# A change to a kernel

A Trainium2 kernel in raw Bass for eight cores. Each change is traced through the code before it is run; then its result is given, and at the end why.

## The inputs

From the reference program:

~~~python
D_MODEL = 2048
BATCH = 8
SEQ = 2048
DEPTH = 1
HEAD_DIM = 64
MIX_WIDTH = D_MODEL
DIFF_WIDTH = MIX_WIDTH // 2
DIFF_HEADS = DIFF_WIDTH // (2 * HEAD_DIM)
SWA_WIDTH = MIX_WIDTH - DIFF_WIDTH
SWA_Q_HEADS = SWA_WIDTH // HEAD_DIM
SWA_KV_HEADS = SWA_Q_HEADS // 4
SWA_GROUP = SWA_Q_HEADS // SWA_KV_HEADS
WINDOW = 128
Q_BLOCK = 128
D_FF = -(-8 * D_MODEL // (3 * 256)) * 256
RMS_EPS = 1e-5
DIFF_Q_COLS = DIFF_HEADS * 2 * HEAD_DIM
DIFF_K_COLS = DIFF_HEADS * 2 * HEAD_DIM
DIFF_V_COLS = DIFF_HEADS * 2 * HEAD_DIM
SWA_Q_COLS = SWA_Q_HEADS * HEAD_DIM
SWA_K_COLS = SWA_KV_HEADS * HEAD_DIM
SWA_V_COLS = SWA_KV_HEADS * HEAD_DIM
IN_COLS = DIFF_Q_COLS + DIFF_K_COLS + DIFF_V_COLS + SWA_Q_COLS + SWA_K_COLS + SWA_V_COLS
def setup_inputs(seed: int = 0) -> dict:
    key = jax.random.key(seed)
    ks = jax.random.split(key, 16)
    f32 = jnp.float32
    nrm = lambda k, shape, s: jax.random.normal(k, shape, f32) * s
    return {
        "x": nrm(ks[0], (BATCH, SEQ, D_MODEL), 1.0),
        "attn_norm_w": 1.0 + nrm(ks[1], (DEPTH, D_MODEL), 0.02),
        "w_in": nrm(ks[2], (DEPTH, D_MODEL, IN_COLS), D_MODEL ** -0.5),
        "lambda_q1": nrm(ks[3], (DEPTH, HEAD_DIM), 0.1),
        "lambda_k1": nrm(ks[4], (DEPTH, HEAD_DIM), 0.1),
        "lambda_q2": nrm(ks[5], (DEPTH, HEAD_DIM), 0.1),
        "lambda_k2": nrm(ks[6], (DEPTH, HEAD_DIM), 0.1),
        "subln_w": 1.0 + nrm(ks[7], (DEPTH, 2 * HEAD_DIM), 0.02),
        "sinks": nrm(ks[8], (DEPTH, SWA_Q_HEADS), 0.5),
        "w_out": nrm(ks[9], (DEPTH, MIX_WIDTH, D_MODEL), MIX_WIDTH ** -0.5),
        "ffn_norm_w": 1.0 + nrm(ks[10], (DEPTH, D_MODEL), 0.02),
        "w_gate": nrm(ks[11], (DEPTH, D_MODEL, D_FF), D_MODEL ** -0.5),
        "w_up": nrm(ks[12], (DEPTH, D_MODEL, D_FF), D_MODEL ** -0.5),
        "w_down": nrm(ks[13], (DEPTH, D_FF, D_MODEL), D_FF ** -0.5),
        "final_norm_w": 1.0 + nrm(ks[14], (D_MODEL,), 0.02),
    }
~~~

## The kernel

This version passes the check below. Parts that the changes do not touch are left out, as marked.

~~~python
import math
from dataclasses import dataclass, field
import numpy as np
import concourse.bass as bass
import concourse.mybir as mybir
from concourse.bass_utils import run_bass_kernel_spmd
F32 = mybir.dt.float32
BF16 = mybir.dt.bfloat16
AF = mybir.ActivationFunctionType
ALU = mybir.AluOpType
AX = mybir.AxisListType
S = 2048
D = 2048
NK = 16
GT = 512
EPS = 1e-5
LAMBDA_INIT = 0.8 - 0.6 * math.exp(-0.3 * 0)
SLOPE_D = [2.0 ** (-8.0 * (h + 1) / 8) for h in range(8)]
SLOPE_S = [2.0 ** (-8.0 * (h + 1) / 16) for h in range(16)]
NSLOT = 5
# ... lines 21 to 26 stand in the diff
VBUF = [0, 0, 1, 1, 0, 0] + [1] * 8 + [0, 0]
VSET = {4: 2, 6: 4, 14: 3}
def heads_of(u):
# ... lines 30 to 32 left out
def qk_columns():
    cols = [np.arange(128) + h * 128 for h in range(8)]
# ... lines 35 to 41 left out
def v_columns():
    cols = [np.concatenate([np.arange(128) + 2048 + h * 128 for h in (a, a - 1)]) for a in (7, 5, 3, 1)]
# ... lines 44 to 52 left out
class Dense:
    kind: str
    a: int
    tg: int
    pieces: list
    unit: int = 0
    count: int = 16
    cost: float = 1.0
# ... lines 61 to 66 stand in the diff
    job: int
    mms: list
    exps: list
    blocks: list
    masks: list
# ... lines 72 to 114 left out
class Plan:
    def __init__(self):
        self.steps = []
        self.groups = []
        self.items = []
        self.jobs = []
        self.pieces = []
        self.piece_last = []
        self.slot = []
        self.slot_turn = []
        self.empty = {"q": 0, "k": 0, "v": 0, "x2": 0, "g": 0, "u": 0}
        self.banks = list(range(8))
        self.turn = 0
        self.rest = []
# ... lines 129 to 131 left out
    def step(self, *s):
        self.steps.append(s)
    def bank(self):
        b = self.banks[self.turn % len(self.banks)]
        self.turn += 1
        return b
    def piece(self, *p):
        self.pieces.append(p)
        self.piece_last.append(-1)
        r = len(self.pieces) - 1
        slot = r if r <= NSLOT else (r - 1) % NSLOT
        self.slot.append(slot)
        self.slot_turn.append(self.slot[:r].count(slot) + 1)
        return r
    def follower(self, r):
        return None if r == NSLOT else r + NSLOT + (1 if r < NSLOT else 0)
    def begin(self, grp):
        n = len(self.groups)
        self.groups.append(grp)
        grp.bank = self.bank()
        grp.first = any(self.piece_last[r] < 0 for r in grp.pieces)
        kind = {"o": "x2", "d": "x2"}.get(grp.kind, grp.kind)
        self.empty[kind] += 1
        grp.seq = self.empty[kind]
        for r in grp.pieces:
            self.piece_last[r] = n
        return n
# ... lines 159 to 174 left out
    def whole(self, grp, empty=True):
        n = self.begin(grp)
        self.step("mm", n, 0, grp.count)
        if empty:
            self.step("ev", n)
        self.release(n)
        return n
    def release(self, n):
        for r in self.groups[n].pieces:
            if r in self.final and self.final[r] == id(self.groups[n]):
                if self.follower(r) is not None:
                    self.step("ld", self.follower(r))
    def stretch(self, groups):
        assert not self.rest
        self.rest = groups
        for grp in groups:
            for r in grp.pieces:
                self.final[r] = id(grp)
    def fill(self, cost):
        self.owed += cost
        while self.rest and self.owed >= 0.5:
            grp = self.rest[0]
            if self.done == 0:
                self.current = self.begin(grp)
                self.turned = 0
            k = min(grp.count - self.done, max(1, int(self.owed / grp.cost + 0.5)))
            ripe = [t for t in self.transposes if t[0] > 0]
            if ripe and self.turned < 2:
                at = grp.count * (2 + self.turned) // 4
                if self.done < at:
                    k = min(k, at - self.done)
                else:
                    self.transposes.remove(ripe[0])
                    self.step("tr", ripe[0][1], self.other_bank(grp.bank))
                    self.turned += 1
            self.step("mm", self.current, self.done, self.done + k)
            self.owed -= k * grp.cost
            self.done += k
            if self.done == grp.count:
                self.rest.pop(0)
                self.done = 0
                self.step("ev", self.current)
                self.release(self.current)
                self.after_group()
    def other_bank(self, b):
        return self.bank() if len(self.banks) > 2 else 1 - b
    def all_transposes(self):
        for t in self.transposes:
            self.step("tr", t[1], self.bank())
        self.transposes = []
# ... lines 225 to 227 left out
    def flush(self):
        self.fill(1e6)
        self.owed = 0.0
# ... lines 231 to 287 left out
        for _ in range(3):
            self.fill(3)
            self.later()
    def build(self):
        self.final = {}
        self.owed = 0.0
        self.due = []
# ... lines 295 to 297 left out
        self.banks, self.turn = [0, 1], 0
# ... lines 299 to 305 left out
        kept = self.rest[-2:]
        self.rest = self.rest[:-2]
        self.run_jobs([(nu - 2, g) for g in range(4)] + [(nu - 1, 0), (nu - 1, 1)], 6)
        self.flush()
        self.rest = kept
# ... lines 311 to 317 left out
    def opening(self):
# ... lines 319 to 322 left out
        waiting = []
        for tg in range(4):
            gq, gk = Dense("q", UNITS[0][1], tg, [q]), Dense("k", 8 + UNITS[0][1], tg, [k])
            gv = [Dense("v", a, 2 * tg + i, v[a], 2 * a, count=32, cost=0.5) for a in range(2) for i in range(2)]
            if tg == 3:
                for grp in (gq, gk, gv[1], gv[3]):
# ... lines 329 to 352 stand in the diff
        while self.due:
            self.later()
# ... lines 355 to 388 stand in the diff
    def outproj_b(self):
# ... lines 390 to 396 stand in the diff
            self.fill(16)
            self.square_last()
            if n in (1, 2):
                self.step("S", 4 + n - 1, self.bank())
            if n in (3, 4):
                self.step("B", 4 + n - 3, self.bank())
            for _ in range(2):
                if n >= 4 and h2 and (h2[0][0] == 0 or n >= 5):
                    self.step("h2", *h2.pop(0))
            if n >= 3:
                self.step("xl", n + 5)
        self.sums_out()
        assert not h2
    def ffn(self, half):
# ... lines 411 to 417 stand in the diff
                self.step("rl", j)
        count = 0
        for t, (f0, f1) in enumerate(THIRDS):
            for f in range(f0, f1):
                for kind in ("g", "u"):
                    r = self.piece("w" + kind, f)
                    self.final[r] = 0
                    pair = [Dense(kind, f, tg, [r]) for tg in tgs]
                    self.final[r] = id(pair[1])
                    for grp in pair:
# ... lines 428 to 433 left out
                        if count > 6 and h2:
                            self.step("h2", *h2.pop(0))
                            if len(h2) >= 3:
                                self.step("rl", 32 - len(h2) + 2)
                        if count > 6 and fo:
# ... lines 439 to 473 stand in the diff
    plan = Plan()
    steps, groups, items, jobs, pieces = plan.steps, plan.groups, plan.items, plan.jobs, plan.pieces
    def din(name, shape):
        return nc.dram_tensor(name, shape, F32, kind="ExternalInput").ap()
    xT = din("xT", [D, S])
# ... lines 479 to 483 left out
    wd = din("wd", [16, 128, 44 * 128])
# ... lines 485 to 497 left out
    X2 = at("X2", [128, NK, 1024], F32, at_a)
    stage = [at(f"stage{i}", [128, NK, GT], F32, at_b + i * 32768) for i in range(2)]
    OB = at("OB", [128, NK, S], BF16, at_b)
# ... lines 501 to 508 left out
    sq_in = at("sq_in", [128, 3, GT], F32, at_c + 33280)
    acc_in = [at(f"acc_in{i}", [128, GT], F32, at_c + 39424 + i * 2048) for i in range(2)]
    sqr = at("sqr", [128, 2, GT], F32, at_c)
    sg = at("sg", [128, 2, GT], F32, at_c + 4096)
    act = at("act", [128, 15, 1024], BF16, at_c + 8192)
    XS = at("XS", [128, 8, GT], F32, at_c + 16384)
    RS = at("RS", [128, 3, GT], F32, at_c + 39424)
    rbc = at("rbc", [128, 4, GT], F32, at_e)
# ... lines 517 to 519 left out
    def const(name, shape, dt):
        n = 2 if dt == BF16 else 4
        for q in shape[1:]:
            n *= q
        t = at(name, shape, dt, place["at"])
        place["at"] += (n + 31) // 32 * 32
        return t
# ... lines 527 to 535 left out
    nw = par[:, 0:48].rearrange("p (a k) -> p a k", a=3)
    sinkbc = par[:, 48:64]
    sublnbc = par[:, 64:192]
    lam4 = par[:, 192:448].rearrange("p (a e) -> p a e", a=4)
    ones = const("ones", [128, 4], F32)
# ... lines 541 to 548 stand in the diff
    vq = const("vq", [128, 4], F32)
    rq = const("rq", [128, 4], F32)
    den = const("den", [128, 2, 4], F32)
    rden = const("rden", [128, 2, 4], F32)
    assert place["at"] <= 16481 + 212863, place["at"]
    ps = nc.alloc_psum_tensor("ps", [128, 8, GT], F32)
    def sem(name):
        return nc.alloc_semaphore(name)
    s_set_pool, s_set_dve, s_set_act = sem("s_set_pool"), sem("s_set_dve"), sem("s_set_act")
# ... lines 558 to 563 stand in the diff
    s_rl = [sem(f"s_rl{i}") for i in range(3)]
    s_st = [sem(f"s_st{d}") for d in range(NK)]
    s_sl = sem("s_sl")
    s_dg = sem("s_dg")
    s_qk = sem("s_qk")
    s_pv = sem("s_pv")
    s_tr = sem("s_tr")
    s_S, s_B = sem("s_S"), sem("s_B")
    s_sq = sem("s_sq")
    s_rb = sem("s_rb")
    s_vev = sem("s_vev")
# ... lines 575 to 586 left out
    s_x2 = sem("s_x2")
# ... lines 588 to 590 left out
    s_rs = sem("s_rs")
    s_rq = sem("s_rq")
    s_von = sem("s_von")
    exp_end, mk_end, diff_seq = [], [], {}
    ne = nm = 0
    for it in items:
        e = []
        for m in range(2):
            ne += len(it.exps)
            e.append(ne)
        exp_end.append(e)
        nm += 1 if it.masks else 0
        mk_end.append(nm)
# ... lines 604 to 610 stand in the diff
    for s in steps:
        if s[0] == "ev":
            grp = groups[s[1]]
            kind = {"k": "q", "d": "o"}.get(grp.kind, grp.kind)
            seq[kind] += 1
            grp.seq = seq[kind]
# ... lines 617 to 623 stand in the diff
    for i, it in enumerate(items):
        for (kt, q, col) in it.blocks:
# ... lines 626 to 636 left out
        return Vs[:, kt, 2 * u[1] + m, :]
    def pv_place(n, m, q):
# ... lines 639 to 646 stand in the diff
        s = plan.slot[r]
        return wr[:, s, :] if s < NSLOT else wx[:]
    def pe_program():
        freed = [None] * 8
        st = {"tr": 0, "x2": 0, "glu": 0, "third": -1}
        def take(b, sem_, value):
            if freed[b] is not None:
                PE.wait_ge(*freed[b])
            freed[b] = (sem_, value)
        def inputs(n, grp, i):
            if grp.kind == "q" and grp.unit == 0:
                PE.wait_ge(s_hT, grp.tg * 16 + i + 1)
            if grp.kind == "o" and i == 0 and grp.a == 0 and grp.tg % 2 == 0:
                PE.wait_ge(s_oT, st["tr"])
            if grp.kind == "g" and i == 0 and grp.a == 0:
                PE.wait_ge(s_h2, 16 * (grp.tg + 1) if grp.tg < 2 else 64)
            if grp.kind == "d" and i == 0 and st["third"] != (grp.tg // 2, grp.k0):
                PE.wait_ge(s_glu, st["glu"] - 2)
            if grp.kind == "d" and i == grp.count - 1 and st["third"] != (grp.tg // 2, grp.k0):
                PE.wait_ge(s_glu, st["glu"])
                st["third"] = (grp.tg // 2, grp.k0)
        def dense(n, a, b):
# ... lines 669 to 680 stand in the diff
                    ins = PE.matmul(out=ps[:, grp.bank, j * 256:(j + 1) * 256], lhsT=hT[:, k, t:t + 128],
                                    rhs=w[:, k % 8 * 256:(k % 8 + 1) * 256], start=(i == 0), stop=(k == 15),
                                    skip_group_check=True)
# ... lines 684 to 691 stand in the diff
                st["glu"] += 1
        def scores(i):
            it = items[i]
            n, g, first, last = jobs[it.job]
            u = UNITS[n]
            if it.first:
                PE.wait_ge(s_qke, max(qk_ready["q", q_row(u), g], qk_ready["k", k_row(u), g]))
            for m in range(2):
                take(score_bank(i, m), s_exp, exp_end[i][m])
            for x, (kt, q0, nq, col) in enumerate(it.mms):
                for m in range(2):
                    r = slice(m * 64, (m + 1) * 64)
                    c = (4 * g + q0) * 128
                    ins = PE.matmul(out=ps[:, score_bank(i, m), col:col + nq * 128],
# ... lines 706 to 709 left out
        def values(i):
            it = items[i]
            n, g, first, last = jobs[it.job]
# ... lines 713 to 724 left out
            for x, (kt, q, col) in enumerate(it.blocks):
                for m in range(2):
# ... lines 727 to 729 left out
                    ins = PE.matmul(out=ps[:, b, c:c + w], lhsT=pT[:, i % 3, m, col:col + 128], rhs=v,
# ... lines 731 to 733 left out
        def transposes(j, b):
# ... lines 735 to 737 left out
            if UNITS[n][0] == "d":
                PE.wait_ge(s_obf, diff_seq[j])
            else:
                PE.wait_ge(s_fr, j + 1)
            tp = ps[:, b, 0:256].bitcast(BF16)
            for q in range(4):
# ... lines 744 to 760 stand in the diff
            ins.then_inc(s_B, 1)
        PE.wait_ge(s_set_pool, 12)
        PE.wait_ge(s_von, 2)
        for s in steps:
            if s[0] == "mm":
# ... lines 766 to 776 left out
    def act_program():
        st = {"e": 0, "ring": 0, "tr": 0}
        def exps(i):
# ... lines 780 to 784 left out
            for m in range(2):
                ACT.wait_ge(s_qk, 2 * i + m + 1)
                for (col, nc_, b) in it.exps:
                    ACT.activation(out=pT[:, i % 3, m, col:col + nc_], in_=ps[:, score_bank(i, m), col:col + nc_],
                                   func=AF.Exp, scale=0.125, bias=bias[:, b[m]:b[m] + 1]).then_inc(s_exp, 1)
# ... lines 790 to 804 stand in the diff
            if grp.kind == "v":
                ACT.wait_ge(s_dg, n + 1)
                if grp.a < 2:
                    ACT.wait_ge(s_rs, grp.tg // 2 + 1)
                for j in range(2):
                    t = 2 * grp.tg + j
                    src = ps[:, grp.bank, j * 256:(j + 1) * 256]
                    if grp.a < 4:
                        dst, src = Vd[VBUF[grp.unit]][:, t, :, 0:128], src.rearrange("p (h e) -> p h e", h=2)
                    else:
                        dst, src = Vs[:, t, :, 0:64], src.rearrange("p (h e) -> p h e", h=4)
                    ins = ACT.activation(out=dst, in_=src, func=AF.Copy, scale=rst[:, t // 4, t % 4:t % 4 + 1])
# ... lines 817 to 823 left out
        def output(j, b):
            n, g, first, last = jobs[j]
# ... lines 826 to 836 left out
        for s in steps:
            if s[0] == "x":
                for k in range(8 * s[2], 8 * s[2] + 8):
                    if k % 4 == 0:
                        ACT.wait_ge(s_x[s[1] % 2][k // 4], 16 * (s[1] // 2 + 1))
# ... lines 842 to 844 left out
            elif s[0] == "qk":
                exps(s[1])
            elif s[0] == "ev":
                empty(s[1])
# ... lines 849 to 858 stand in the diff
                if sid in (4, 5):
                    ACT.wait_ge(s_qke, 104)
                elif sid in (6, 7):
                    ACT.wait_ge(s_h2, 32)
                elif sid in (8, 9):
# ... lines 864 to 870 stand in the diff
        sq_at = {}
        def chained(ins):
            ins.then_inc(s_dch, 1)
            st["dch"] += 1
        def add_square(sid, k):
            DVE.wait_ge(s_sq, sq_at[sid, k])
# ... lines 877 to 884 stand in the diff
            for k in range(8 * half, 8 * half + 8):
                if k % 4 == 0:
                    DVE.wait_ge(s_x[tg % 2][k // 4], 16 * (tg // 2 + 1))
                DVE.tensor_scalar(out=hT[:, k, tg * GT:(tg + 1) * GT], in0=stage[tg % 2][:, k, :],
                                  scalar1=nw[:, 0, k:k + 1], scalar2=None, op0=ALU.mult).then_inc(s_hT, 1)
                st["sq"] += 1
                sq_at[tg, k] = st["sq"]
                if k >= 2:
                    add_square(tg, k - 1)
            if half:
                add_square(tg, NK - 1)
        def empty(n):
# ... lines 897 to 903 stand in the diff
                DVE.wait_ge(s_dg, n + 1)
                dst = Qb[grp.unit % 2] if grp.kind == "q" else Kb[KBUF[grp.unit]]
                DVE.tensor_tensor(out=dst[:, grp.tg * GT:(grp.tg + 1) * GT], in0=src, in1=rbc[:, grp.tg, :],
                                  op=ALU.mult).then_inc(s_qke, 1)
            elif grp.kind == "u":
# ... lines 909 to 911 left out
                DVE.wait_ge(s_sil, grp.seq)
                DVE.wait_ge(s_dg, n + 1)
                f = grp.a - THIRDS[grp.a // 15][0]
                DVE.tensor_tensor(out=act[:, f, grp.tg % 2 * GT:(grp.tg % 2 + 1) * GT],
                                  in0=sg[:, (grp.seq - 1) % 2, :], in1=src, op=ALU.mult).then_inc(s_glu, 1)
            else:
                if grp.kind == "o" and grp.tg >= 2:
                    j = 2 * grp.a + grp.tg - 2
# ... lines 920 to 926 stand in the diff
                    else:
                        DVE.wait_ge(s_xa[grp.a], 16 if grp.tg < 2 else 32)
                    st["x2"][grp.tg, grp.a] = grp.seq
                DVE.wait_ge(s_dg, n + 1)
                DVE.tensor_tensor(out=dst, in0=src, in1=dst, op=ALU.add).then_inc(s_x2, 1)
        def mask(i):
            it = items[i]
            DVE.wait_ge(s_exp, exp_end[i][1])
            for x, (col, nb, which) in enumerate(it.masks):
                tile = (maskC if which == "C" else maskP)[:]
                for m in range(2 if nb > 1 else 1):
                    if nb > 1:
                        blk = pT[:, i % 3, m, col:col + nb * 128].rearrange("p (q e) -> p q e", e=128)
                        ins = DVE.tensor_tensor(out=blk, in0=blk, in1=tile.unsqueeze(1).broadcast_to([128, nb, 128]),
                                                op=ALU.mult)
                    else:
                        blk = pT[:, i % 3, :, col:col + 128]
                        ins = DVE.tensor_tensor(out=blk, in0=blk, in1=tile.unsqueeze(1).broadcast_to([128, 2, 128]),
# ... lines 945 to 974 left out
        def window_output(j, u, last):
# ... lines 976 to 985 left out
            for m in range(2):
                ins = DVE.tensor_tensor(out=obf[:, j % NOBF, :, m * 64:(m + 1) * 64], in0=o[m][:, :, 0:64],
                                        in1=rden[:, m, :].unsqueeze(2).broadcast_to([128, 4, 64]), op=ALU.mult)
            ins.then_inc(s_fr, 1)
        def normalised(j):
# ... lines 991 to 993 left out
            for q in range(4):
                ins = DVE.scalar_tensor_tensor(out=obf[:, j % NOBF, q, :], in0=ost[:, q, :], scalar=rq[:, q:q + 1],
                                               in1=sublnbc, op0=ALU.mult, op1=ALU.mult)
            ins.then_inc(s_obf, 1)
        def ffn_input(tg, k):
            if tg < 2:
                if k == 0:
                    DVE.wait_ge(s_rb, 4 + tg + 1)
                    DVE.wait_ge(s_x2, 32)
                src = tile_of(tg, k)
            else:
                j = 2 * k + tg - 2
                if j == 0:
                    DVE.wait_ge(s_rb, 8)
                DVE.wait_ge(s_rl[j % 3], 16 * (j // 3 + 1))
# ... lines 1009 to 1020 stand in the diff
            DVE.tensor_tensor(out=lam4[:, 0, :], in0=lam4[:, 0, :], in1=lam4[:, 1, :], op=ALU.mult).then_inc(s_set_dve, 1)
            DVE.tensor_tensor(out=lam4[:, 2, :], in0=lam4[:, 2, :], in1=lam4[:, 3, :], op=ALU.mult).then_inc(s_set_dve, 1)
# ... lines 1023 to 1026 left out
            for h in range(7, 1, -1):
                b = BIAS_AT["g", h, -3]
                DVE.tensor_scalar(out=bias[:, b:b + 16], in0=Tg[:], scalar1=SLOPE_D[h], scalar2=None,
                                  op0=ALU.mult).then_inc(s_set_dve, 1)
# ... lines 1031 to 1048 left out
        for s in steps:
# ... lines 1050 to 1052 left out
                    constants()
            elif s[0] == "ev":
                empty(s[1])
# ... lines 1056 to 1062 stand in the diff
            elif s[0] == "f1":
                n, g, first, last = jobs[s[1]]
                if UNITS[n][0] == "d":
                    diff_output(s[1], last)
                else:
                    window_output(s[1], UNITS[n], last)
            elif s[0] == "f1b":
                if s[1] in diff_seq:
                    head_squares(s[1])
            elif s[0] == "f2":
# ... lines 1073 to 1084 stand in the diff
                final(*s[1:])
    def pool_program():
        st = {"set": 0}
        def made(ins):
            ins.then_inc(s_set_pool, 1)
            st["set"] += 1
        def selected(tile, op, fill, base_, pattern, cm):
            POOL.wait_ge(s_set_pool, st["set"])
            made(POOL.affine_select(out=tile[:], in_=tile[:], compare_op=op, fill=fill, base=base_, pattern=pattern,
                                    channel_multiplier=cm))
        def source(name, a, *more):
# ... lines 1096 to 1099 left out
            if name == "wd":
                f0, f1 = THIRDS[more[0]]
                return wd[a][:, f0 * 128:f1 * 128], (f1 - f0) * 128
            return {"wo": wo, "wg": wg, "wu": wu}[name][a], 2048
        def load(r):
            if r >= len(pieces):
                return
            if r > NSLOT:
# ... lines 1108 to 1116 stand in the diff
        selected(identf, ALU.not_equal, 1.0, 0, [[-1, 128]], 1)
        made(POOL.memset(ones[:], 1.0))
        made(POOL.memset(nh[:], -0.5))
        made(POOL.memset(maskC[:], 1.0))
        selected(maskC, ALU.is_ge, 0.0, 0, [[1, 128]], -1)
        made(POOL.memset(maskP[:], 1.0))
        selected(maskP, ALU.is_ge, 0.0, -1, [[-1, 128]], 1)
        made(POOL.iota(Tg[:], pattern=[[-128, 16]], base=128, channel_multiplier=1,
                       allow_small_or_imprecise_dtypes=True))
        made(POOL.iota(Td[:], pattern=[[-128, 5]], base=-64, channel_multiplier=1,
# ... lines 1127 to 1132 stand in the diff
            if s[0] == "ld" and s[1] > NSLOT:
# ... lines 1134 to 1140 stand in the diff
                    POOL.wait_ge(s_vq, diff_seq[j])
                    POOL.tensor_tensor(out=rq[:], in0=vq[:], in1=nh[:], op=ALU.pow).then_inc(s_rq, 1)
                if j == first4:
                    POOL.wait_ge(s_pv, last3 + 1)
                    POOL.memset(Vs[:, :, :, 64:66], 1.0).then_inc(s_von, 1)
    def sp_program():
# ... lines 1147 to 1152 stand in the diff
            for q in range(4):
                SP.dma_start(out=stage[tg % 2][:, 4 * q:4 * q + 4, :],
                             in_=xT_k[:, 4 * q:4 * q + 4, tg * GT:(tg + 1) * GT]).then_inc(s_x[tg % 2][q], 16)
        def second_half_x(j):
            d, tg = j // 2, 2 + j % 2
            if j >= 8:
                SP.wait_ge(s_xt[j % 8], 16 * (j // 8))
                SP.wait_ge(s_sq, sq_at[(j - 8) // 2, 2 + j % 2])
            SP.dma_start(out=XS[:, j % 8, :],
                         in_=xT[d * 128:(d + 1) * 128, tg * GT:(tg + 1) * GT]).then_inc(s_xl[j % 8], 16)
        SP.dma_start(out=par[:], in_=params).then_inc(s_par, 16)
        x_load(0)
        for tg in range(1, 4):
            x_load(tg)
        for s in steps:
            if s[0] == "xa":
                SP.wait_ge(s_dg, 144)
                for d in range(NK):
                    SP.dma_start(out=X2[:, d, :], in_=xT[d * 128:(d + 1) * 128, 0:1024]).then_inc(s_xa[d], 16)
            elif s[0] == "xb":
                SP.wait_ge(s_pv, len(items))
                for j in range(8):
                    second_half_x(j)
            elif s[0] == "xl":
# ... lines 1177 to 1188 stand in the diff
                SP.wait_ge(s_xt[j % 8], 16 * (j // 8 + 1))
                if j < 3:
                    SP.wait_ge(s_tr, 64)
                else:
# ... lines 1193 to 1203 stand in the diff
                SP.dma_start(out=X2[:, d, :].rearrange("p (t n) -> p t n", t=2),
# ... lines 1205 to 1211 stand in the diff
    pool_program()
    sp_program()
    return nc
# ... lines 1215 to 1240 left out
~~~

## The check

Each version is built for the chip and then run in the instruction-level simulator with its race detector on. The run must end, and the outputs must be finite and agree with the reference within bounds. A version can fail by a data race, a semaphore race, a deadlock, NaN or inf, wrong values, a read of memory that it has not written, or a refusal by the build. The simulator fills memory that was never written with NaN and refuses most reads of bytes that still belong to an earlier tile.

## Change 1, to the kernel above

~~~diff
--- before.py
+++ after.py
@@ -21,6 +21,8 @@
 NOBF = 3
 LAG = 2
 THIRDS = [(0, 15), (15, 30), (30, 44)]
+SPANS = [(t, 0, GT) for _ in range(2) for t in range(4)] + [(0, 0, GT), (1, 0, GT), (2, 0, GT), (3, 0, 256), (3, 256, GT)]
+NSPAN = len(SPANS)
 UNITS = ([("d", h) for h in range(7, 1, -1)] + [("w", c, i) for c in range(2) for i in range(4)]
          + [("d", 1), ("d", 0)])
 KBUF = [0, 1, 0, 1, 0, 1] + [0] * 4 + [1] * 4 + [0, 1]
@@ -61,6 +63,8 @@
     first: bool = False
     k0: int = 0
     bank: int = 0
+    cols: tuple = (0, GT)
+    sid: int = -1
     seq: int = 0
 @dataclass
 class Item:
@@ -329,24 +333,25 @@
                     for r in grp.pieces:
                         self.final[r] = id(grp)
             self.step("x", tg, 0)
-            for n in waiting:
+            for n in waiting[:2]:
                 self.step("ev", n)
             self.step("x", tg, 1)
-            waiting = [self.begin(gq), self.begin(gk)]
+            for n in waiting[2:]:
+                self.step("ev", n)
             if tg == 0:
+                waiting = [self.begin(gq), self.begin(gk)]
                 for i in range(NK):
                     for n in waiting:
                         self.step("mm", n, i, i + 1)
                 self.step("S", tg, self.bank())
+                waiting.append(self.whole(gv[0], False))
+                self.step("B", tg, self.bank())
+                waiting += [self.whole(x, False) for x in gv[1:]]
             else:
-                self.step("mm", waiting[0], 0, NK)
-                self.release(waiting[0])
                 self.step("S", tg, self.bank())
-                self.step("mm", waiting[1], 0, NK)
-                self.release(waiting[1])
-            waiting.append(self.whole(gv[0], False))
-            self.step("B", tg, self.bank())
-            waiting += [self.whole(x, False) for x in gv[1:]]
+                waiting = [self.whole(gq, False)]
+                self.step("B", tg, self.bank())
+                waiting += [self.whole(x, False) for x in [gk] + gv]
         for n in waiting:
             self.step("ev", n)
     def outproj_a(self, nu):
@@ -355,34 +360,33 @@
         groups = []
         for d in range(NK):
             r = self.piece("wo", d)
-            groups += [Dense("o", d, tg, [r]) for tg in range(2)]
-        head, tail = groups[:12], groups[12:]
+            groups += [Dense("o", d, tg, [r], sid=4 + tg) for tg in range(2)]
         for grp in groups:
             for r in grp.pieces:
                 self.final[r] = id(grp)
         self.hooks = [self.square_last]
         self.sums = []
-        self.rest = head
+        self.rest = groups[:12]
         self.all_transposes()
         self.run_jobs([(nu - 1, 3)], 12)
         self.drain()
         self.flush()
-        while self.due:
+        self.banks = list(range(8))
+        self.rest = groups[12:]
+        for _ in range(3):
+            self.fill(8)
             self.later()
-        self.all_transposes()
+        self.flush()
         self.step("xb")
-        self.banks = list(range(8))
-        self.rest = tail
-        self.flush()
         self.sums_out()
         self.hooks = []
+        assert not self.transposes and not self.due
     def square_last(self):
         grp = self.groups[-1]
-        which = 2 if grp.kind == "d" else 1
-        self.step("sq", which, grp.tg, grp.a)
+        self.step("sq", grp.sid, grp.a)
         self.sums_out()
         if grp.a:
-            self.sums.append((which, grp.tg, grp.a))
+            self.sums.append((grp.sid, grp.a))
     def sums_out(self):
         while self.sums:
             self.step("ac", *self.sums.pop(0))
@@ -390,7 +394,7 @@
         groups = []
         for d in range(NK):
             r = self.piece("wo", d)
-            groups += [Dense("o", d, tg, [r]) for tg in (2, 3)]
+            groups += [Dense("o", d, tg, [r], sid=4 + tg) for tg in (2, 3)]
         self.stretch(groups)
         h2 = [(tg, k) for tg in (0, 1) for k in range(NK)]
         for n in range(32):
@@ -411,7 +415,7 @@
         tgs = (2 * half, 2 * half + 1)
         n = 0
         h2 = [(tg, k) for k in range(NK) for tg in (2, 3)] if half == 0 else []
-        fo = [(0, d, tg) for d in range(NK) for tg in (0, 1)] if half == 1 else []
+        fo = [(8 + tg, d) for d in range(NK) for tg in (0, 1)] if half == 1 else []
         sid = 6 if half == 0 else 8
         for j in range(3):
             if half == 0:
@@ -439,35 +443,46 @@
                             self.step("fo", *fo.pop(0))
                             if len(fo) % 2 == 0:
                                 self.step("xr", 15 - len(fo) // 2)
-            last = half == 1 and t == 2
-            order = [(d, tg) for d in range(NK) for tg in tgs]
-            if last:
-                order = [(d, tg) for tg in tgs for d in range(NK)]
+                if half == 1 and t == 2 and f % 2:
+                    self.step("lw", (f - f0) // 2)
             self.sums = []
-            fb = [(1, d, 2) for d in range(NK)]
-            r = -1
-            for i, (d, tg) in enumerate(order):
-                if last or i % 2 == 0:
-                    r = self.piece("wd", d, t)
-                grp = Dense("d", d, tg, [r], count=f1 - f0, k0=t)
-                self.final[r] = id(grp) if last or i % 2 else 0
-                self.whole(grp)
-                if t == 2:
-                    self.square_last()
-                if last and i == 17:
-                    self.step("S", 10, self.bank())
-                if last and i == 19:
-                    self.step("B", 10, self.bank())
-                if last and i > 20:
-                    for _ in range(2):
-                        if fb:
-                            self.step("fo", *fb.pop(0))
+            if half == 1 and t == 2:
+                self.last_third()
+                break
+            for d in range(NK):
+                r = self.piece("wd", d, t)
+                pair = [Dense("d", d, tg, [r], count=f1 - f0, k0=t, sid=8 + tg) for tg in tgs]
+                self.final[r] = id(pair[1])
+                for grp in pair:
+                    self.whole(grp)
+                    if t == 2:
+                        self.square_last()
             self.sums_out()
-        if half == 1:
-            self.step("S", 11, self.bank())
-            self.step("B", 11, self.bank())
+    def last_third(self):
+        for d in range(7, NK):
+            self.step("lw", d)
+        fo = []
+        for sid in range(10, NSPAN):
+            tg, c0, c1 = SPANS[sid]
             for d in range(NK):
-                self.step("fo", 1, d, 3)
+                self.whole(Dense("d", d, tg, [], count=14, k0=2, cols=(c0, c1), sid=sid))
+                self.square_last()
+                if sid > 10 and d == 1:
+                    self.step("S", sid - 1, self.bank())
+                if sid > 10 and d == 3:
+                    self.step("B", sid - 1, self.bank())
+                    fo += [(sid - 1, x) for x in range(NK)]
+                if fo:
+                    self.step("fo", *fo.pop(0))
+                if fo and sid == 12:
+                    self.step("fo", *fo.pop(0))
+            self.sums_out()
+        for f in fo:
+            self.step("fo", *f)
+        self.step("S", NSPAN - 1, self.bank())
+        self.step("B", NSPAN - 1, self.bank())
+        for d in range(NK):
+            self.step("fo", NSPAN - 1, d)
 def build_nc():
     nc = bass.Bass("TRN2", target_bir_lowering=False)
     PE, ACT, DVE, POOL, SP = nc.tensor, nc.scalar, nc.vector, nc.gpsimd, nc.sync
@@ -541,8 +556,8 @@
     nh = const("nh", [128, 4], F32)
     lsm = const("lsm", [128, 8], F32)
     nlam = const("nlam", [128, 1], F32)
-    vv = const("vv", [128, 12, 4], F32)
-    rst = const("rst", [128, 12, 4], F32)
+    vv = const("vv", [128, NSPAN, 4], F32)
+    rst = const("rst", [128, NSPAN, 4], F32)
     rr = const("rr", [128, 2, 4], F32)
     rn = const("rn", [128, 4], F32)
     ssq = const("ssq", [128, 4], F32)
@@ -558,6 +573,7 @@
     s_par = sem("s_par")
     s_x = [[sem(f"s_x{i}{q}") for q in range(4)] for i in range(2)]
     s_w = [sem(f"s_w{i}") for i in range(NSLOT + 1)]
+    s_wl = [sem(f"s_wl{d}") for d in range(NK)]
     s_xa = [sem(f"s_xa{d}") for d in range(NK)]
     s_xl = [sem(f"s_xl{i}") for i in range(8)]
     s_xt = [sem(f"s_xt{i}") for i in range(8)]
@@ -604,7 +620,7 @@
     for j, (n, g, a, b) in enumerate(jobs):
         if UNITS[n][0] == "d":
             diff_seq[j] = len(diff_seq) + 1
-    ac_done = [15, 30, 45, 60, 90, 90, 120, 120, 150, 150, 165, 180]
+    ac_done = [15, 30, 45, 60, 90, 90, 120, 120, 150, 150, 165, 180, 195]
     n_sum = {"q": s_qke, "k": s_qke, "v": s_vev, "o": s_x2, "d": s_x2, "g": s_sil, "u": s_glu}
     seq = {"q": 0, "v": 0, "o": 0, "g": 0, "u": 0}
     qk_ready, v_ready, x2_at = {}, {}, {}
@@ -617,7 +633,7 @@
             if kind == "q":
                 qk_ready[grp.kind, grp.a, grp.tg] = grp.seq
             if grp.kind == "o" or grp.kind == "d" and grp.k0 == 2:
-                x2_at[1 if grp.kind == "o" else 2, grp.tg, grp.a] = grp.seq
+                x2_at[grp.sid, grp.a] = grp.seq
             if kind == "v":
                 v_ready[grp.a, grp.tg] = grp.seq
     last_of = {}
@@ -639,8 +655,16 @@
         if UNITS[n][0] == "w":
             return 5 + m, q * 66
         return (5 + m, q * 130) if q < 3 else (7, m * 130)
-    def tile_of(tg, d):
-        return X2[:, d, (tg % 2) * GT:(tg % 2 + 1) * GT]
+    def tile_of(tg, d, c0=0, c1=GT):
+        return X2[:, d, tg % 2 * GT + c0:tg % 2 * GT + c1]
+    def acc_of(sid):
+        tg, c0, c1 = SPANS[sid]
+        return acc_in[tg % 2][:] if sid < 4 else rbc[:, 2 + tg % 2, c0:c1]
+    def rbc_of(sid):
+        tg, c0, c1 = SPANS[sid]
+        return rbc[:, tg if sid < 4 else tg % 2, c0:c1]
+    def kept(d, f):
+        return OB[:, d % 8 * 2 + f // 7, d // 8 * 1024 + f % 7 * 128:d // 8 * 1024 + (f % 7 + 1) * 128]
     def score_bank(i, m):
         return 2 + (2 * i + m) % 3
     def slot(r):
@@ -669,12 +693,14 @@
             grp = groups[n]
             if a == 0:
                 take(grp.bank, n_sum[grp.kind], grp.seq)
+                if not grp.pieces and grp.sid == 10:
+                    PE.wait_ge(s_wl[grp.a], 32)
                 if grp.first:
                     for r in grp.pieces:
                         PE.wait_ge(s_w[plan.slot[r]], 16 * plan.slot_turn[r])
             for i in range(a, b):
                 inputs(n, grp, i)
-                w = slot(grp.pieces[i // 8 % 2 if grp.kind == "v" else 0])
+                w = slot(grp.pieces[i // 8 % 2 if grp.kind == "v" else 0]) if grp.pieces else None
                 if grp.kind == "v":
                     j, k = i // 16, i % 16
                     t = (2 * grp.tg + j) * 128
@@ -684,8 +710,10 @@
                 else:
                     rhs = {"q": hT, "k": hT, "d": act}.get(grp.kind, OB)
                     c = (grp.tg % 2 if grp.kind == "d" else grp.tg) * GT
-                    ins = PE.matmul(out=ps[:, grp.bank, :], lhsT=w[:, i * 128:(i + 1) * 128],
-                                    rhs=rhs[:, i, c:c + GT], start=(i == 0), stop=(i == grp.count - 1))
+                    c0, c1 = grp.cols
+                    ins = PE.matmul(out=ps[:, grp.bank, c0:c1],
+                                    lhsT=w[:, i * 128:(i + 1) * 128] if grp.pieces else kept(grp.a, i),
+                                    rhs=rhs[:, i, c + c0:c + c1], start=(i == 0), stop=(i == grp.count - 1))
                 if i == grp.count - 1:
                     ins.then_inc(s_dg, 1)
             if grp.kind == "u" and b == grp.count:
@@ -744,17 +772,18 @@
                 ins = PE.transpose(out=tp[:, q * 128:(q + 1) * 128], in_=obf[:, j % NOBF, q, :], identity=ident[:])
             ins.then_inc(s_tr, 1)
         def sums(sid, b):
-            acc = acc_in[sid % 2] if sid < 4 else rbc[:, 2 + sid % 2, :]
+            acc = acc_of(sid)
+            n = (SPANS[sid][2] - SPANS[sid][1]) // 128
             take(b, s_v, sid + 1)
             PE.wait_ge(s_ac, ac_done[sid])
-            for j in range(4):
+            for j in range(n):
                 ins = PE.matmul(out=ps[:, b, j:j + 1], lhsT=acc[:, j * 128:(j + 1) * 128], rhs=ones[:, 0:1],
                                 start=(j == 0), stop=True, skip_group_check=True)
             ins.then_inc(s_S, 1)
         def spread(sid, b):
             take(b, s_rb, sid + 1)
             PE.wait_ge(s_rs, sid + 1)
-            for j in range(4):
+            for j in range((SPANS[sid][2] - SPANS[sid][1]) // 128):
                 ins = PE.matmul(out=ps[:, b, j * 128:(j + 1) * 128],
                                 lhsT=rst[:, sid, j:j + 1].broadcast_to([128, 128]), rhs=identf[:],
                                 start=(j == 0), stop=True, skip_group_check=True)
@@ -790,15 +819,15 @@
         def square(sid, k, src):
             if k == 0:
                 if sid >= 2:
-                    ACT.wait_ge(s_S, sid - 1)
-                dst = acc_in[sid % 2][:] if sid < 4 else rbc[:, 2 + sid % 2, :]
+                    ACT.wait_ge(s_S, min(sid - 1, 10))
+                dst = acc_of(sid)
             else:
                 r = st["ring"]
                 st["ring"] += 1
                 n = 3 if sid < 4 else 2
                 if r >= n:
                     ACT.wait_ge(s_ac, r - n + 1)
-                dst = sq_in[:, r % 3, :] if sid < 4 else sqr[:, r % 2, :]
+                dst = sq_in[:, r % 3, :] if sid < 4 else sqr[:, r % 2, SPANS[sid][1]:SPANS[sid][2]]
             ACT.activation(out=dst, in_=src, func=AF.Square).then_inc(s_sq, 1)
         def empty(n):
             grp = groups[n]
@@ -849,10 +878,10 @@
             elif s[0] == "tr":
                 output(*s[1:])
             elif s[0] == "sq":
-                which, tg, d = s[1:]
-                ACT.wait_ge(s_x2, x2_at[which, tg, d])
-                src = XS[:, (2 * d + tg - 2) % 8, :] if which == 1 and tg >= 2 else tile_of(tg, d)
-                square(4 * which + tg, d, src)
+                sid, d = s[1:]
+                tg, c0, c1 = SPANS[sid]
+                ACT.wait_ge(s_x2, x2_at[sid, d])
+                square(sid, d, XS[:, (2 * d + tg - 2) % 8, :] if sid in (6, 7) else tile_of(tg, d, c0, c1))
             elif s[0] == "B":
                 sid, b = s[1:]
                 ACT.wait_ge(s_B, sid + 1)
@@ -864,7 +893,7 @@
                     ACT.wait_ge(s_h2, 64)
                 elif sid >= 10:
                     ACT.wait_ge(s_fo, 32)
-                ACT.activation(out=rbc[:, sid if sid < 4 else sid % 2, :], in_=ps[:, b, :],
+                ACT.activation(out=rbc_of(sid), in_=ps[:, b, 0:SPANS[sid][2] - SPANS[sid][1]],
                                func=AF.Copy).then_inc(s_rb, 1)
     def dve_program():
         st = {"sq": 0, "ac": 0, "dch": 0, "h2": 0, "x2": {}}
@@ -877,8 +906,8 @@
             if st["ac"]:
                 DVE.wait_ge(s_ac, st["ac"])
             r = st["ac"]
-            acc = acc_in[sid % 2][:] if sid < 4 else rbc[:, 2 + sid % 2, :]
-            src = sq_in[:, r % 3, :] if sid < 4 else sqr[:, r % 2, :]
+            acc = acc_of(sid)
+            src = sq_in[:, r % 3, :] if sid < 4 else sqr[:, r % 2, SPANS[sid][1]:SPANS[sid][2]]
             st["ac"] += 1
             DVE.tensor_tensor(out=acc, in0=acc, in1=src, op=ALU.add).then_inc(s_ac, 1)
         def prepare(tg, half):
@@ -897,7 +926,7 @@
             grp = groups[n]
             if grp.kind in ("v", "g"):
                 return
-            src = ps[:, grp.bank, :]
+            src = ps[:, grp.bank, grp.cols[0]:grp.cols[1]]
             if grp.kind in ("q", "k"):
                 if grp.unit == 0:
                     DVE.wait_ge(s_rb, grp.tg + 1)
@@ -920,7 +949,7 @@
                     DVE.wait_ge(s_xl[j % 8], 16 * (j // 8 + 1))
                     dst = XS[:, j % 8, :]
                 else:
-                    dst = tile_of(grp.tg, grp.a)
+                    dst = tile_of(grp.tg, grp.a, *grp.cols)
                     before = st["x2"].get((grp.tg, grp.a))
                     if before:
                         DVE.wait_ge(s_x2, before)
@@ -1009,12 +1038,13 @@
                 src = RS[:, j % 3, :]
             DVE.scalar_tensor_tensor(out=OB[:, k, tg * GT:(tg + 1) * GT], in0=src, scalar=nw[:, 1, k:k + 1],
                                      in1=rbc[:, tg % 2, :], op0=ALU.mult, op1=ALU.mult).then_inc(s_h2, 1)
-        def final(half, d, tg):
+        def final(sid, d):
+            tg, c0, c1 = SPANS[sid]
             if d == 0:
-                DVE.wait_ge(s_rb, 8 + tg + 1)
-            DVE.wait_ge(s_x2, x2_at[2, tg, d])
-            dst = tile_of(tg, d)
-            DVE.scalar_tensor_tensor(out=dst, in0=dst, scalar=nw[:, 2, d:d + 1], in1=rbc[:, tg % 2, :],
+                DVE.wait_ge(s_rb, sid + 1)
+            DVE.wait_ge(s_x2, x2_at[sid, d])
+            dst = tile_of(tg, d, c0, c1)
+            DVE.scalar_tensor_tensor(out=dst, in0=dst, scalar=nw[:, 2, d:d + 1], in1=rbc_of(sid),
                                      op0=ALU.mult, op1=ALU.mult).then_inc(s_fo, 1)
         def constants():
             DVE.wait_ge(s_par, 16)
@@ -1056,7 +1086,8 @@
             elif s[0] == "S":
                 sid, b = s[1:]
                 DVE.wait_ge(s_S, sid + 1)
-                DVE.tensor_scalar(out=vv[:, sid, :], in0=ps[:, b, 0:4], scalar1=1.0 / D, scalar2=EPS, op0=ALU.mult,
+                n = (SPANS[sid][2] - SPANS[sid][1]) // 128
+                DVE.tensor_scalar(out=vv[:, sid, 0:n], in0=ps[:, b, 0:n], scalar1=1.0 / D, scalar2=EPS, op0=ALU.mult,
                                   op1=ALU.add).then_inc(s_v, 1)
             elif s[0] == "mk":
                 mask(s[1])
@@ -1073,12 +1104,10 @@
                 if s[1] in diff_seq:
                     normalised(s[1])
             elif s[0] == "sq":
-                which, tg, d = s[1:]
                 st["sq"] += 1
-                sq_at[4 * which + tg, d] = st["sq"]
+                sq_at[s[1], s[2]] = st["sq"]
             elif s[0] == "ac":
-                which, tg, d = s[1:]
-                add_square(4 * which + tg, d)
+                add_square(*s[1:])
             elif s[0] == "h2":
                 ffn_input(*s[1:])
             elif s[0] == "fo":
@@ -1108,9 +1137,19 @@
                 POOL.wait_ge(s_dg, plan.piece_last[before[r]] + 1)
             src, n = source(*pieces[r])
             POOL.dma_start(out=slot(r)[:, 0:n], in_=src).then_inc(s_w[plan.slot[r]], 16)
+        def load_kept(d):
+            if d == 0:
+                POOL.wait_ge(s_dg, last_in[0] + 1)
+            if d == 8:
+                POOL.wait_ge(s_dg, last_in[1] + 1)
+            for h in range(2):
+                f0 = (THIRDS[2][0] + 7 * h) * 128
+                c = d // 8 * 1024
+                POOL.dma_start(out=OB[:, d % 8 * 2 + h, c:c + 896], in_=wd[d][:, f0:f0 + 896]).then_inc(s_wl[d], 16)
         before = {plan.follower(r): r for r in range(len(pieces))}
-        for r in range(NSLOT + 1):
-            load(r)
+        last_in = [max(n for n, grp in enumerate(groups) if grp.kind == "u" and grp.tg // 2 == h) for h in range(2)]
+        load(0)
+        load(1)
         made(POOL.memset(ident[:], 0.0))
         selected(ident, ALU.not_equal, 1.0, 0, [[-1, 128]], 1)
         made(POOL.memset(identf[:], 0.0))
@@ -1127,6 +1166,9 @@
                        allow_small_or_imprecise_dtypes=True))
         for i in range(2):
             POOL.memset(Vd[i][:, :, :, 128:130], 1.0).then_inc(s_von, 1)
+        POOL.wait_ge(s_x[0][3], 16)
+        for r in range(2, NSLOT + 1):
+            load(r)
         last3 = max(b for (n, g, a, b) in jobs if n == 3)
         first4 = min(j for j, (n, g, a, b) in enumerate(jobs) if n == 4)
         for s in steps:
@@ -1134,7 +1176,11 @@
                 load(s[1])
             elif s[0] == "S":
                 POOL.wait_ge(s_v, s[1] + 1)
-                POOL.tensor_tensor(out=rst[:, s[1], :], in0=vv[:, s[1], :], in1=nh[:], op=ALU.pow).then_inc(s_rs, 1)
+                n = (SPANS[s[1]][2] - SPANS[s[1]][1]) // 128
+                POOL.tensor_tensor(out=rst[:, s[1], 0:n], in0=vv[:, s[1], 0:n], in1=nh[:, 0:n],
+                                   op=ALU.pow).then_inc(s_rs, 1)
+            elif s[0] == "lw":
+                load_kept(s[1])
             elif s[0] == "f1b":
                 j = s[1]
                 if j in diff_seq:
@@ -1147,6 +1193,8 @@
         st = {"fo": 0, "sq": 64}
         sq_at = {}
         def x_load(tg):
+            if tg == 1:
+                SP.wait_ge(s_x[0][3], 16)
             if tg >= 2:
                 SP.wait_ge(s_hT, 16 * (tg - 1))
                 SP.wait_ge(s_sq, 16 * (tg - 1))
@@ -1177,12 +1225,12 @@
                 if s[1] < 32:
                     second_half_x(s[1])
             elif s[0] == "sq":
-                which, tg, d = s[1:]
+                sid, d = s[1:]
                 st["sq"] += 1
-                if which == 1 and tg >= 2:
-                    j = 2 * d + tg - 2
-                    sq_at[d, tg] = st["sq"]
-                    SP.wait_ge(s_x2, x2_at[1, tg, d])
+                if sid in (6, 7):
+                    j = 2 * d + sid - 6
+                    sq_at[d, sid - 4] = st["sq"]
+                    SP.wait_ge(s_x2, x2_at[sid, d])
                     SP.dma_start(out=x2s[j], in_=XS[:, j % 8, :]).then_inc(s_xt[j % 8], 16)
             elif s[0] == "rl":
                 j = s[1]
@@ -1193,11 +1241,12 @@
                     SP.wait_ge(s_h2, 32 + j - 2)
                 SP.dma_start(out=RS[:, j % 3, :], in_=x2s[j]).then_inc(s_rl[j % 3], 16)
             elif s[0] == "fo":
-                half, d, tg = s[1:]
+                sid, d = s[1:]
+                tg, c0, c1 = SPANS[sid]
                 st["fo"] += 1
                 SP.wait_ge(s_fo, st["fo"])
-                SP.dma_start(out=out[d * 128:(d + 1) * 128, tg * GT:(tg + 1) * GT],
-                             in_=tile_of(tg, d)).then_inc(s_st[d] if half == 0 else s_sl, 16)
+                SP.dma_start(out=out[d * 128:(d + 1) * 128, tg * GT + c0:tg * GT + c1],
+                             in_=tile_of(tg, d, c0, c1)).then_inc(s_st[d] if sid < 10 else s_sl, 16)
             elif s[0] == "xr":
                 d = s[1]
                 SP.wait_ge(s_st[d], 32)
@@ -1205,7 +1254,7 @@
                              in_=x2s[2 * d:2 * d + 2].rearrange("j p n -> p j n")).then_inc(s_xa[d], 16)
         for d in range(NK):
             SP.wait_ge(s_st[d], 32)
-        SP.wait_ge(s_sl, 16 * 32)
+        SP.wait_ge(s_sl, 16 * 16 * (NSPAN - 10))
     pe_program()
     act_program()
     dve_program()
~~~

### Trace

1. Hunks in order.
 - `SPANS`/`NSPAN`: 13 norm passes, with token group 3's final norm split into columns 0:256 and 256:512.
 - `Dense` gains `cols` and `sid`.
 - `opening`: order of q, k, v, S, B and eviction steps.
 - `outproj_a`: eight banks are taken earlier, and the pending attention stages are mixed into the tail groups.
 - `square_last`, `outproj_b`, `ffn`: keys become `sid`.
 - `last_third`: new, with weights kept in OB.
 - `vv`, `rst` grow to 13 rows; 16 semaphores `s_wl`; `ac_done` gains 195.
 - `acc_of`, `rbc_of`, `kept`, `tile_of` slices; PE, ACT, DVE, Pool and SP follow.
 - Pool: first loads split, plus `load_kept`. SP: `x_load(1)` waits; final wait on `s_sl`.

2. Opening banks. Group 0: q0, k1, S2, v3, B4, v5, v6, v7. Group 1: S0, q1, B2, k3, v4 to v7. S1 takes bank 0 after `s_qke` 1, which DVE raises between `x(1,0)` and `x(1,1)`; S1 needs `s_ac` 30, produced after `x(1,1)`. DVE's q eviction needs `s_rb` 1, from B0, which is ahead of it on PE and ACT. Bank 3 (k of group 1) waits for group 0's v on ACT, emptied after `x(1,1)`. In group 2, S0 follows `s_v` 2 and q1 follows group 1's q. No cycle.

3. `waiting[:2]`: does it always hold q and k? Group 0 gives `[gq, gk, gv0, ...]`; later groups give `[gq]` plus `[gk] + gv`. Yes. `grp.seq` is recomputed from the "ev" order, so `take` uses matching counts. v and k read hT behind q's `s_hT` waits on PE.

4. First loads. Pool waits `s_x[0][3]` at 16 before loads 2 to 5, and SP waits the same before `x_load(1)`. `x_load(0)` is already issued and is the only source of the first 16. The next increment of that semaphore comes from `x_load(2)`, behind `s_hT` 16, and hT needed the first 16 already. So neither wait can be met by a different transfer. The Pool constants precede the wait and depend on nothing after it.

5. `outproj_a`. Groups 12 to 31 now begin on all eight banks while `self.transposes` still holds the last two jobs. `fill(8)` is half a group, so one `later()` comes before group 12's "ev", and two before group 13's. Token groups 0 and 1 read OB columns 0:1024, while the last two jobs write columns 1024 to 2047, so the unfinished transposes are not operands. `outproj_b`'s first group waits `s_oT` for every transpose emitted, and `assert not self.transposes and not self.due` holds the plan to that.

6. Are PV banks 5 to 7 emptied before a tail group writes them? Formerly `all_transposes` made PE wait `s_obf` or `s_fr` first. Dense groups now rely on `take`, which waits on `freed[b]`. The lines in `values` that would record banks 5 to 7, and those of `drain` and `later`, are left out. Scores register their banks with `take(score_bank(i, m), s_exp, ...)`, and the opening hands all eight banks over, so `values` has to deal with them somehow. Nothing printed shows a fault; this remains open.

7. `xb` on SP waits `s_pv` for all items, as it did, so the ordering of its loads is unchanged.

8. `sid` keys. Output projection gives 4 to 7; down projection 8 + tg, so groups 0 and 1 give 8, 9. In half 1, thirds 0 and 1 carry 10 and 11 but `x2_at` records only `k0 == 2`. `ac_done`: 150 before sid 10, then 165, 180, 195, each 15 adds. `sums_out` ends each span before its S step. SP's `sq_at[d, sid - 4]` is keyed by tg 2 or 3, matching `second_half_x`.

9. Kept weights. `lw` in the loop: f = 31, 33, ..., 43 gives d = 0 to 6; `last_third` gives 7 to 15. `kept(0,0)` is row 0, columns 0:128; `kept(7,13)` is row 15, columns 768:896; `kept(15,13)` is row 15, columns 1792:1920. `load_kept` writes rows 2(d%8)+h, 896 columns from 0 or 1024, which is the same bytes. The source ends at (37+7)·128 = 5632, wd's width. F32 to BF16 is a cast, which the Trainium skill's DMA page assigns to GpSimd.

10. Who still reads those OB bytes? Columns 0:1024 are read by g and u of half 0; d = 0 waits `s_dg` past their last u. Columns 1024:2048 are read by half 1; d = 8 waits past its last u. Is Pool stuck at d = 8 while PE needs weights? All g/u loads are emitted before `lw` 7, and no third-2 "wd" pieces exist. PE waits `s_wl[grp.a]` at 32 for sid 10: two DMAs of 16, the full sum. Sids 11 and 12 follow on PE.

11. Empty `pieces`: `first` is False, `release` loops over nothing, `w` is None and unused. Both matmul operands are bf16. The first `d` group waits `s_glu` at total−2, and at i = 13 the total, so act rows 12 and 13 are covered: row 13 is the last pair.

12. Accumulators. sid 10 uses rbc row 2, last read by S of sid 8; `s_S` 9 covers it. sids 11 and 12 use halves of row 3, last read by S of sid 9; both wait 10 through `min(sid - 1, 10)`. Could the half-width ring be overwritten? ACT waits `s_ac` r−1 for two slots, whatever the columns, and DVE adds in the same order.

13. Broadcast rows. sid 10 writes row 0; 11 and 12 write halves of row 1. ACT waits `s_fo` 32, the end of the finals of sids 8 and 9. sid 12 leaves sid 11's half alone. `spread` fills PSUM columns 0:256 and ACT reads 0:256; `rst[:, sid, 0:n]`, n = 2, is all that is written and read.

14. Evictions and finals. sid 12's matmul writes PSUM 256:512 and DVE reads the same. `before` for sid 12 is sid 11's count, already met. `final(11, d)` waits `s_rb` 12, which follows all of that span's squares, and touches columns 0:256 only. SP waits `s_fo` per store.

15. Counts of "fo". In sid 11, d = 3 appends 16 and pops through d = 15, 13 times. sid 12 pops 2 at d = 0 and 1 at d = 1, then from d = 3 two each: 16 by d = 10. The last 16 come at the end: 48 stores, and 16·16·3 = 768 on `s_sl`. `s_st[d]` receives 32 from sids 8 and 9. At sid 11, d = 3, DVE's first final waits on B of sid 10, already ahead on every queue.

16. Space. `vv` and `rst` go from 192 to 208 bytes, rounded to 224: 64 bytes more in all. The preceding total cannot be formed from the printed lines. Sixteen more semaphores stay inside the 256 on the core, of which some are reserved, from the printed allocations.

17. Weighing. Every new access in the last third closes. The riskiest is the weight load into OB, closed by the two `POOL.wait_ge(s_dg, ...)` on `last_in[0] + 1` and `last_in[1] + 1` and by `PE.wait_ge(s_wl[grp.a], 32)`. The remaining doubt is the earlier use of PV banks, resting on unprinted lines. The forecast is a pass.

Verdict before the run: it passes the check (chance of passing: 76 in 100).

### Result

The version passed the check. It also gave the right result on a Trainium2 chip.

## Why change 1 passed

A near version failed with a data race:

~~~text
RaceCondition: Single-core race (core 0)
WRITE(OB_47) without proper synchronization with prior op WRITE(OB_47) that updates s_wl0 to 16, but this WRITE only waited on s_wl0 >= 0. Both are SDMA packets (numbered per (queue, engine) ring, over the whole run, in the order their producers registered them): prior is packets on SWDGE queue 0 (qPoolDynamic) engines 0,1,2,3,4,5,6,7,8,9,10,11,12,13,14,15 (#304 on engine 0); current is packets on SWDGE queue 0 (qPoolDynamic) engines 0,1,2,3,4,5,6,7,8,9,10,11,12,13,14,15 (#307 on engine 0): same ring (engine 0), but no packet from #304 up to (not including) #307 carries DMB or WB, and a bit on [cut]
[cut]
~~~

From that version to this one:

~~~diff
--- before.py
+++ after.py
@@ -444,6 +444,6 @@
                             if len(fo) % 2 == 0:
                                 self.step("xr", 15 - len(fo) // 2)
-                    if half == 1 and t == 2 and f % 2:
-                        self.step("lw", (f - f0) // 2)
+                if half == 1 and t == 2 and f % 2:
+                    self.step("lw", (f - f0) // 2)
             self.sums = []
             if half == 1 and t == 2:
~~~

The new access that could most easily break is `load_kept`: Pool DMAs that cast wd into OB and do not wait for one another. In this version `if half == 1 and t == 2 and f % 2:` stands at the level of the `for f` loop, outside `for kind in ("g", "u")`. Odd f from 31 to 43 emits `lw` 0 to 6 once each, and `last_third` adds 7 to 15. Each d gets two DMAs to different rows, `d % 8 * 2 + h`; d and d + 8 share those rows but write from columns 0 and 1024, so no byte is written twice. Old readers are held off by the two `s_dg` waits on `last_in`, and PE waits `s_wl[grp.a]` at 32, the full sum of the two.

In the near version the same lines stood inside the kind loop, so `lw` was emitted for g and again for u. The message shows it: one write to OB raises `s_wl0` to 16, and a later write to OB on the same queue had waited only for `s_wl0 >= 0`. The pair is likely the h = 0 DMA of the first and of the repeated `load_kept(0)`. The rule comes from the message and the skill's DMA page: one queue does not order a DMA's write after an earlier DMA's write to the same bytes; the page's cure is a wait on the first's completion semaphore. With four DMAs on one count, 32 also no longer names a pair. Both copies carry the same source bytes; the near version on a chip is not run.

The trace in hindsight. The forecast was right. Steps 9 and 10 decided it: `lw` once for each d, disjoint rows, the `s_dg` waits and the sum 32. The trace never tested how often the inner loop emits `lw`, though its list of f is correct.

Step 5 is false in "two before group 13's": three `later()` calls precede that "ev", since each `fill(8)` is half of a 16-matmul group. Step 10 is false in "no third-2 "wd" pieces exist": half 0 creates 16 of them, half 1 none.

Step 6 rested on the left-out lines of `values`, `drain` and `later`; the pass and the chip's right result settle that doubt about banks 5 to 7 for this build.

To carry over. When a change adds a DMA step inside nested planning loops, count how often it is emitted for each destination: a repeat is a second write that the queue does not order, and it also breaks a wait on the exact sum of that semaphore.
